# Stick-breaking attention scores from split float32r queries and keys in a two-pair ring, projection lead of three, and reordered transposes around the layer norms

A Trainium2 kernel in raw Bass, reviewed for correctness before it was run.

## The reference

~~~python
import math
import jax, jax.numpy as jnp
from jax import lax
import numpy as np
D_MODEL = 1024
BATCH = 1
SEQ = 512
DEPTH = 2
CHUNK = 64
LEFT_CHUNKS = 8
BAND_CHUNKS = LEFT_CHUNKS + 1
BAND_LEN = BAND_CHUNKS * CHUNK
HEAD_DIM = 64
MIX_A_WIDTH = D_MODEL // 2
MIX_B_WIDTH = D_MODEL - MIX_A_WIDTH
A_HEADS = MIX_A_WIDTH // HEAD_DIM
MAX_REL = 2 * CHUNK
SSM_GROUP = 16
SSM_GROUPS = MIX_B_WIDTH // SSM_GROUP
SSM_STATE = 64
DT_MIN = 1e-3
DT_MAX = 1e-1
C_WIDTH = D_MODEL
C_HEADS = C_WIDTH // HEAD_DIM
SB_BLOCK = 128
D_FF = -(-8 * D_MODEL // (3 * 256)) * 256
DEEPNORM_ALPHA = (2 * DEPTH) ** 0.25
DEEPNORM_BETA = (8 * DEPTH) ** -0.25
LN_EPS = 1e-5
N_EVEN = (DEPTH + 1) // 2
N_ODD = DEPTH // 2
EVEN_IN = 3 * MIX_A_WIDTH + MIX_B_WIDTH
ODD_IN = 3 * C_WIDTH
kernel_name = "hybrid_chunkattn_s5_stickbreak_deepnorm"
def layer_norm(x, g, b):
    xf = x.astype(jnp.float32)
    mu = jnp.mean(xf, axis=-1, keepdims=True)
    var = jnp.mean(jnp.square(xf - mu), axis=-1, keepdims=True)
    y = (xf - mu) * lax.rsqrt(var + LN_EPS) * g.astype(jnp.float32) + b.astype(jnp.float32)
    return y.astype(x.dtype)
def chunk_band_attention(q, k, v, rel_table):
    b_, s_, _ = q.shape
    n_chunks = s_ // CHUNK
    def heads(t):
        return t.reshape(b_, n_chunks, CHUNK, A_HEADS, HEAD_DIM).transpose(0, 3, 1, 2, 4)
    band = jnp.arange(n_chunks)[:, None] + jnp.arange(BAND_CHUNKS)[None, :]
    valid = jnp.repeat(band >= LEFT_CHUNKS, CHUNK, axis=1)
    q_pos = LEFT_CHUNKS * CHUNK + jnp.arange(CHUNK)
    k_pos = jnp.arange(BAND_LEN)
    rel = jnp.clip(q_pos[:, None] - k_pos[None, :], -MAX_REL, MAX_REL) + MAX_REL
    bias = rel_table[:, rel].astype(jnp.float32)
    scale = HEAD_DIM ** -0.5
    pad = ((0, 0), (LEFT_CHUNKS, 0), (0, 0), (0, 0))
    def one_sequence(args):
        qh, kh, vh = args
        kb = jnp.pad(kh, pad)[:, band].reshape(A_HEADS, n_chunks, BAND_LEN, HEAD_DIM)
        vb = jnp.pad(vh, pad)[:, band].reshape(A_HEADS, n_chunks, BAND_LEN, HEAD_DIM)
        s = jnp.einsum('hcqd,hckd->hcqk', qh, kb).astype(jnp.float32) * scale + bias[:, None]
        s = jnp.where(valid[None, :, None, :], s, -1e30)
        p = jax.nn.softmax(s, axis=-1)
        return jnp.einsum('hcqk,hckd->hcqd', p.astype(vb.dtype), vb)
    o = lax.map(one_sequence, (heads(q), heads(k), heads(v)))
    return o.transpose(0, 2, 3, 1, 4).reshape(b_, s_, MIX_A_WIDTH)
def _complex_affine_combine(e1, e2):
    a1r, a1i, b1r, b1i = e1
    a2r, a2i, b2r, b2i = e2
    ar = a2r * a1r - a2i * a1i
    ai = a2r * a1i + a2i * a1r
    br = a2r * b1r - a2i * b1i + b2r
    bi = a2r * b1i + a2i * b1r + b2i
    return (ar, ai, br, bi)
def s5_mixer(u, lam_re, lam_im, b_re, b_im, c_re, c_im, d_skip, log_dt, glu_w, glu_b):
    b_, s_, _ = u.shape
    f32 = jnp.float32
    ug = u.reshape(b_, s_, SSM_GROUPS, SSM_GROUP).astype(f32)
    dt = jnp.exp(log_dt.astype(f32))[:, None]
    lr = lam_re.astype(f32)
    li = lam_im.astype(f32)
    mag = jnp.exp(lr * dt)
    ar = mag * jnp.cos(li * dt)
    ai = mag * jnp.sin(li * dt)
    den = lr * lr + li * li
    fr = ((ar - 1.0) * lr + ai * li) / den
    fi = (ai * lr - (ar - 1.0) * li) / den
    br_, bi_ = b_re.astype(f32), b_im.astype(f32)
    bbar_r = fr[..., None] * br_ - fi[..., None] * bi_
    bbar_i = fr[..., None] * bi_ + fi[..., None] * br_
    bu_r = jnp.einsum('bsgi,gpi->sbgp', ug, bbar_r)
    bu_i = jnp.einsum('bsgi,gpi->sbgp', ug, bbar_i)
    a_r = jnp.broadcast_to(ar[None, None], (s_, 1, SSM_GROUPS, SSM_STATE))
    a_i = jnp.broadcast_to(ai[None, None], (s_, 1, SSM_GROUPS, SSM_STATE))
    _, _, x_r, x_i = lax.associative_scan(_complex_affine_combine, (a_r, a_i, bu_r, bu_i), axis=0)
    y = (jnp.einsum('sbgp,gip->bsgi', x_r, c_re.astype(f32))
         - jnp.einsum('sbgp,gip->bsgi', x_i, c_im.astype(f32))
         + d_skip.astype(f32) * ug)
    y = jax.nn.gelu(y).reshape(b_, s_, MIX_B_WIDTH)
    y = y * jax.nn.sigmoid(y @ glu_w.astype(f32) + glu_b.astype(f32))
    return y.astype(u.dtype)
def stick_breaking_attention(q, k, v):
    b_, s_, _ = q.shape
    def heads(t):
        return t.reshape(b_, s_, C_HEADS, HEAD_DIM).transpose(0, 2, 1, 3)
    qh, kh, vh = heads(q), heads(k), heads(v)
    scale = HEAD_DIM ** -0.5
    outs = []
    for blk in range(s_ // SB_BLOCK):
        t0 = blk * SB_BLOCK
        end = t0 + SB_BLOCK
        qb = qh[:, :, t0:end]
        kp = kh[:, :, :end]
        vp = vh[:, :, :end]
        z = jnp.einsum('bhqd,bhkd->bhqk', qb, kp).astype(jnp.float32) * scale
        t_idx = t0 + jnp.arange(SB_BLOCK)
        s_idx = jnp.arange(end)
        strict = s_idx[None, :] < t_idx[:, None]
        log_keep = jnp.where(strict, jax.nn.log_sigmoid(-z), 0.0)
        rev = lax.cumsum(log_keep, axis=3, reverse=True)
        after = jnp.concatenate([rev[..., 1:], jnp.zeros_like(rev[..., :1])], axis=-1)
        w = jnp.where(strict, jnp.exp(jax.nn.log_sigmoid(z) + after), 0.0)
        outs.append(jnp.einsum('bhqk,bhkd->bhqd', w.astype(vp.dtype), vp))
    o = jnp.concatenate(outs, axis=2)
    return o.transpose(0, 2, 1, 3).reshape(b_, s_, C_WIDTH)
def swiglu(x, w1, w3, w2):
    return (jax.nn.silu(x @ w1) * (x @ w3)) @ w2
def setup_inputs(seed: int = 0) -> dict:
    key = jax.random.key(seed)
    ks = jax.random.split(key, 24)
    f32 = jnp.float32
    nrm = lambda k, shape, s: jax.random.normal(k, shape, f32) * s
    x = jax.random.normal(ks[0], (BATCH, SEQ, D_MODEL), f32)
    even_w_in = nrm(ks[1], (N_EVEN, D_MODEL, EVEN_IN), D_MODEL ** -0.5)
    even_rel_bias = nrm(ks[2], (N_EVEN, A_HEADS, 2 * MAX_REL + 1), 0.1)
    n_idx = jnp.arange(SSM_STATE, dtype=f32)
    ssm_lambda_re = -0.5 + nrm(ks[3], (N_EVEN, SSM_GROUPS, SSM_STATE), 0.01)
    ssm_lambda_im = jnp.broadcast_to(math.pi * n_idx, (N_EVEN, SSM_GROUPS, SSM_STATE)).astype(f32)
    b_scale = (2 * SSM_GROUP) ** -0.5
    ssm_b_re = nrm(ks[4], (N_EVEN, SSM_GROUPS, SSM_STATE, SSM_GROUP), b_scale)
    ssm_b_im = nrm(ks[5], (N_EVEN, SSM_GROUPS, SSM_STATE, SSM_GROUP), b_scale)
    c_scale = (2 * SSM_STATE) ** -0.5
    ssm_c_re = nrm(ks[6], (N_EVEN, SSM_GROUPS, SSM_GROUP, SSM_STATE), c_scale)
    ssm_c_im = nrm(ks[7], (N_EVEN, SSM_GROUPS, SSM_GROUP, SSM_STATE), c_scale)
    ssm_d = nrm(ks[8], (N_EVEN, SSM_GROUPS, SSM_GROUP), 1.0)
    ssm_log_dt = jax.random.uniform(ks[9], (N_EVEN, SSM_GROUPS), f32, math.log(DT_MIN), math.log(DT_MAX))
    ssm_glu_w = nrm(ks[10], (N_EVEN, MIX_B_WIDTH, MIX_B_WIDTH), MIX_B_WIDTH ** -0.5)
    ssm_glu_b = nrm(ks[11], (N_EVEN, MIX_B_WIDTH), 0.01)
    even_w_out = nrm(ks[12], (N_EVEN, D_MODEL, D_MODEL), DEEPNORM_BETA * D_MODEL ** -0.5)
    odd_w_in = nrm(ks[13], (N_ODD, D_MODEL, ODD_IN), D_MODEL ** -0.5)
    odd_w_out = nrm(ks[14], (N_ODD, C_WIDTH, D_MODEL), DEEPNORM_BETA * C_WIDTH ** -0.5)
    ffn_w1 = nrm(ks[15], (DEPTH, D_MODEL, D_FF), D_MODEL ** -0.5)
    ffn_w3 = nrm(ks[16], (DEPTH, D_MODEL, D_FF), D_MODEL ** -0.5)
    ffn_w2 = nrm(ks[17], (DEPTH, D_FF, D_MODEL), DEEPNORM_BETA * D_FF ** -0.5)
    ln_mix_g = 1.0 + nrm(ks[18], (DEPTH, D_MODEL), 0.01)
    ln_mix_b = nrm(ks[19], (DEPTH, D_MODEL), 0.01)
    ln_ffn_g = 1.0 + nrm(ks[20], (DEPTH, D_MODEL), 0.01)
    ln_ffn_b = nrm(ks[21], (DEPTH, D_MODEL), 0.01)
    return {"x": x, "even_w_in": even_w_in, "even_rel_bias": even_rel_bias,
            "ssm_lambda_re": ssm_lambda_re, "ssm_lambda_im": ssm_lambda_im,
            "ssm_b_re": ssm_b_re, "ssm_b_im": ssm_b_im, "ssm_c_re": ssm_c_re, "ssm_c_im": ssm_c_im,
            "ssm_d": ssm_d, "ssm_log_dt": ssm_log_dt, "ssm_glu_w": ssm_glu_w, "ssm_glu_b": ssm_glu_b,
            "even_w_out": even_w_out, "odd_w_in": odd_w_in, "odd_w_out": odd_w_out,
            "ffn_w1": ffn_w1, "ffn_w3": ffn_w3, "ffn_w2": ffn_w2,
            "ln_mix_g": ln_mix_g, "ln_mix_b": ln_mix_b, "ln_ffn_g": ln_ffn_g, "ln_ffn_b": ln_ffn_b}
def reference(x, even_w_in, even_rel_bias, ssm_lambda_re, ssm_lambda_im, ssm_b_re, ssm_b_im,
              ssm_c_re, ssm_c_im, ssm_d, ssm_log_dt, ssm_glu_w, ssm_glu_b, even_w_out,
              odd_w_in, odd_w_out, ffn_w1, ffn_w3, ffn_w2, ln_mix_g, ln_mix_b, ln_ffn_g, ln_ffn_b):
    h = x
    for layer in range(DEPTH):
        if layer % 2 == 0:
            e = layer // 2
            proj = h @ even_w_in[e]
            qa, ka, va, ub = jnp.split(proj, [MIX_A_WIDTH, 2 * MIX_A_WIDTH, 3 * MIX_A_WIDTH], axis=-1)
            oa = chunk_band_attention(qa, ka, va, even_rel_bias[e])
            ob = s5_mixer(ub, ssm_lambda_re[e], ssm_lambda_im[e], ssm_b_re[e], ssm_b_im[e],
                          ssm_c_re[e], ssm_c_im[e], ssm_d[e], ssm_log_dt[e], ssm_glu_w[e], ssm_glu_b[e])
            mix = jnp.concatenate([oa, ob], axis=-1) @ even_w_out[e]
        else:
            o = layer // 2
            qc, kc, vc = jnp.split(h @ odd_w_in[o], 3, axis=-1)
            mix = stick_breaking_attention(qc, kc, vc) @ odd_w_out[o]
        h = layer_norm(DEEPNORM_ALPHA * h + mix, ln_mix_g[layer], ln_mix_b[layer])
        ffn = swiglu(h, ffn_w1[layer], ffn_w3[layer], ffn_w2[layer])
        h = layer_norm(DEEPNORM_ALPHA * h + ffn, ln_ffn_g[layer], ln_ffn_b[layer])
    return h
_drawn_inputs = setup_inputs
def setup_inputs(seed=0):
    import zlib
    import numpy as np
    out = dict(_drawn_inputs(seed))
    spreads = {}
    factors = {'even_rel_bias': 8.0,
     'ssm_lambda_re': 64.0,
     'ssm_lambda_im': 64.0,
     'ssm_b_re': 64.0,
     'ssm_b_im': 64.0,
     'ssm_c_re': 64.0,
     'ssm_c_im': 64.0,
     'ssm_log_dt': 64.0,
     'ssm_glu_b': 64.0,
     'ln_mix_g': 3.944,
     'ln_mix_b': 3.942,
     'ln_ffn_g': 11.864,
     'ln_ffn_b': 11.313}
    for name, (base, spread) in spreads.items():
        noise = np.random.default_rng([zlib.crc32(name.encode()), seed]).standard_normal(out[name].shape)
        drawn = base * np.exp(spread * noise) if base else spread * noise
        out[name] = __import__('jax').numpy.asarray(drawn.astype(out[name].dtype))
    for name, factor in factors.items():
        out[name] = (out[name] * factor).astype(out[name].dtype)
    return out
~~~

## The kernel before

This version passed the check below.

Parts that the change does not touch are left out, as marked.

~~~python
import math
from contextlib import ExitStack
import numpy as np
import concourse.bass as bass
from concourse import mybir
P = 128
D = 1024
S = 512
KT = D // P
NT = S // P
DFF = 2816
FT = DFF // P
WA = 512
AT = WA // P
HD = 64
A_HEADS = WA // HD
C_HEADS = D // HD
CHUNK = 64
MAX_REL = 2 * CHUNK
NREL = 2 * MAX_REL + 1
G, GI, PS = 32, 16, 64
PAIRS = G // 2
GQ = G // AT
PQ = PAIRS // AT
L = P // GI
NC = S // L
ALPHA = 4.0 ** 0.25
EPS = 1e-5
QSCALE = HD ** -0.5
MASKED = -1e30
WB = 1024
RAW = 3
WS = 5
TAIL = 4
ALU = mybir.AluOpType
ACT = mybir.ActivationFunctionType
F32 = mybir.dt.float32
F32R = mybir.dt.float32r
AX = mybir.AxisListType
# ... lines 40 to 42 left out
ROUNDER = 1.5 * 2.0 ** 23
PI_BELOW = 3.1415925
TRI = {0: 0, 1: 512, 3: 896, 2: 1024}
TRI_W = 1280
def build(nc, x, even_w_in, rel, lam_re, lam_im, b_re, b_im, c_re, c_im, d_skip, log_dt, glu_w, glu_b,
# ... lines 48 to 63 left out
    GLU = len(blocks)
    for b in range(2):
        blocks.append(glu_w[0][:, b * 256:(b + 1) * 256].rearrange("(k p) n -> p k n", p=P))
    EOUT = len(blocks)
    for k in range(KT):
        row_tiles(ewo, k * P, 0, D)
    FFN = [len(blocks), 0]
# ... lines 71 to 78 left out
    OV = len(blocks)
    for k in range(KT):
        row_tiles(owi, k * P, 2 * D, D)
    OQK = len(blocks)
# ... lines 83 to 85 left out
    OOUT = len(blocks)
# ... lines 87 to 89 left out
    NBLK = len(blocks)
    ctx = ExitStack()
    with ctx:
        base = 16512
        fence = ctx.enter_context(nc.sbuf_tensor("fence", [P, (229344 - base) // 4], F32))
        at = [base]
        def put(name, shape, dt=F32, off=None):
            o = at[0] if off is None else off
            t = nc.alloc_sbuf_tensor_at(name, shape, dt, offset=o)
# ... lines 99 to 166 left out
        pw = even("pw", [P, 3, PAIRS, L + 1])
        par = even("par", [P, 7, PAIRS])
        ph = even("ph", [P, 2, 2, PAIRS])
        dd = even("dd", [GI, G, GI])
        kept = even("kept", [P, 2, S])
        t4 = [sg[:, i // 2, (i % 2) * 256:(i % 2 + 1) * 256] for i in range(4)]
        pl, o = put("pl", [PAIRS, 24, P], F32, g_region)
        reltab, o = put("reltab", [A_HEADS, NREL], F32, o)
        relext, o = put("relext", [A_HEADS, 5 * P], F32, o)
        dt2, o = put("dt2", [PAIRS, 2], F32, o)
        assert o <= g_region + 2 * 4 * AT * S
        cdr, o = put("cdr", [P, AT, 2, PS], F32, g_region + 2 * 4 * AT * S)
        cdi, o = put("cdi", [P, AT, 2, PS], F32, o)
        yhi, o = put("yhi", [P, AT, S], F32R, g_region)
        ylo, o = put("ylo", [P, AT, S], F32R, o)
        oq, o = put("oq", [P, KT, S], F32, g_region)
        ok, o = put("ok", [P, KT, S], F32, o)
        ov, o = put("ov", [P, NT, D], F32, o)
        lg, o = put("lg", [P, TRI_W], F32, o)
        sp, o = put("sp", [P, TRI_W], F32, o)
        sphi, o = put("sphi", [P, TRI_W], F32R, o)
        splo, o = put("splo", [P, TRI_W], F32R, o)
        wt, o = put("wt", [P, 3, TRI_W], F32, o)
        assert o <= g_region + 2 * 4 * FT * S, o - g_region
        ps = ctx.enter_context(nc.psum_tensor("ps", [P, 8, S], F32))
        psf = ps[:].rearrange("p b n -> p (b n)")
        u_dram = nc.dram_tensor("u_scratch", (AT, P, S), F32, kind="Internal").ap()
        y_dram = nc.dram_tensor("y_scratch", (AT, P, S), F32, kind="Internal").ap()
        rel_dram = nc.dram_tensor("rel_scratch", (A_HEADS, 5 * P), F32, kind="Internal").ap()
        def sem(name):
            return ctx.enter_context(nc.semaphore(name))
        w_landed = [sem(f"w_landed{i}") for i in range(RAW)]
        w_hi, w_lo, w_used = sem("w_hi"), sem("w_lo"), sem("w_used")
        x_landed = [sem(f"x_landed{i}") for i in range(NT)]
        lam_landed, b_landed, c_landed, rel_landed, glub_landed, d_landed = (
            sem(n) for n in ("lam_landed", "b_landed", "c_landed", "rel_landed", "glub_landed", "d_landed"))
        const_ready, const_zero = sem("const_ready"), sem("const_zero")
        turned, x_hi, x_ready = sem("turned"), sem("x_hi"), sem("x_ready")
        proj_out, v_out = sem("proj_out"), sem("v_out")
        dt_ready, m_ready, mag_ready, arg_ready, trig_ready = (
            sem(n) for n in ("dt_ready", "m_ready", "mag_ready", "arg_ready", "trig_ready"))
        pl_ready, pl_turned, par_read, c_turned, par_out = (
            sem(n) for n in ("pl_ready", "pl_turned", "par_read", "c_turned", "par_out"))
        u_stored, y_stored = sem("u_stored"), sem("y_stored")
        u_landed = [sem(f"u_landed{i}") for i in range(AT)]
        y_landed = [sem(f"y_landed{i}") for i in range(AT)]
        toep_landed = sem("toep_landed")
        wn_ready, cx_ready, gk_ready, xs_ready = (
            sem(n) for n in ("wn_ready", "cx_ready", "gk_ready", "xs_ready"))
        ssm_done = sem("ssm_done")
        ssm_out = [sem(f"ssm_out{i}") for i in range(2)]
        tables_ready, pool_self = sem("tables_ready"), sem("pool_self")
        relext_ready, rel_stored = sem("relext_ready"), sem("rel_stored")
        bias_landed = [sem(f"bias_landed{i}") for i in range(2)]
        s_done, s_biased, s_negmax, s_exp, p_ready, pt_done, pt_out, pv_done, ao_hi, ao_out = (
            sem(n) for n in ("s_done", "s_biased", "s_negmax", "s_exp", "p_ready", "pt_done", "pt_out",
                             "pv_done", "ao_hi", "ao_out"))
        ao_kept = sem("ao_kept")
        y_gelu, y_hi, y_ready, glu_done, glu_sig, ob_ready, ob_hi, mix_b = (
            sem(n) for n in ("y_gelu", "y_hi", "y_ready", "glu_done", "glu_sig", "ob_ready", "ob_hi", "mix_b"))
        acc_done, var_ready, std_ready, rstd_ready, scaled, h_ready, h_last, lnp_landed, h_landed = (
            sem(n) for n in ("acc_done", "var_ready", "std_ready", "rstd_ready", "scaled", "h_ready", "h_last",
                             "lnp_landed", "h_landed"))
        silu_ready, g_ready, g_hi, g_lo = (sem(n) for n in ("silu_ready", "g_ready", "g_hi", "g_lo"))
        ov_out, oqk_out = sem("ov_out"), sem("oqk_out")
        z_done, l_ready, z_read, sp_raw, sp_masked, sp_hi, sp_lo, r_done, lw_ready, w_exp, w_ready, opv_done, o_out = (
            sem(n) for n in ("z_done", "l_ready", "z_read", "sp_raw", "sp_masked", "sp_hi", "sp_lo", "r_done", "lw_ready",
                             "w_exp", "w_ready", "opv_done", "o_out"))
        omix_hi, omix = sem("omix_hi"), sem("omix")
        dve_self, act_self = sem("dve_self"), sem("act_self")
        out_stored = sem("out_stored")
        ITEMS = [(hd, i) for hd in range(A_HEADS) for i in range(NT)]
        TICKS = len(ITEMS) + NT - 1
        STEPS = 7
        SSM_BANK = (7, 5)
        def ssm_steps(n):
            after = [(n // STEPS - 1, 5), (n // STEPS - 1, 6)] if n % STEPS == 0 else []
            now = [(n // STEPS, n % STEPS)] if n % STEPS < 5 else []
            return [(q, st) for q, st in after + now if 0 <= q < AT]
        def ssm_read(q, st):
            k = STEPS * q + st
            return ssm_out[k % 2], k // 2 + 1
        X_USED = 24
        def qk_of(n):
            return n // 4 + 2 if n % 4 == 3 and n // 4 + 2 < 2 * AT else None
        block = ctx.enter_context(nc.Block())
        @block.sync
        def _(sp_):
            eng = nc.sync
            issued = [0]
            def weights_upto(n):
                while issued[0] < min(n, NBLK):
                    b = issued[0]
                    if b >= RAW:
                        sp_.wait_ge(w_lo, b - RAW + 1)
                    src = blocks[b]
                    dst = raw[:, b % RAW, :].rearrange("p (k n) -> p k n", k=src.shape[1])
                    eng.dma_start(dst, src).then_inc(w_landed[b % RAW], 16)
                    issued[0] += 1
            xt = x[0].rearrange("(t p) d -> t p d", p=P)
            eng.dma_start(pl[:, 7, :], lam_re[0].rearrange("(a b) p -> a (b p)", b=2)).then_inc(lam_landed, 16)
# ... lines 268 to 281 left out
            eng.dma_start(dd[:].rearrange("i g j -> i (g j)"),
                          d_skip[0].rearrange("g j -> (g j)").partition_broadcast(GI)).then_inc(d_landed, 16)
            eng.dma_start(glub[:], glu_b[0].rearrange("(t p) -> p t", p=P), allow_slow_non_contiguous=True).then_inc(glub_landed, 16)
            weights_upto(5)
            for q in range(AT):
# ... lines 287 to 360 left out
        def _(pool):
# ... lines 362 to 373 left out
            split = [0]
            def lower_upto(n):
                while split[0] < min(n, NBLK):
                    b = split[0]
                    pool.wait_ge(w_hi, b + 1)
                    eng.tensor_tensor(wlo[:, b % WS, :], raw[:, b % RAW, :], whi[:, b % WS, :].bitcast(F32),
                                      ALU.subtract).then_inc(w_lo, 1)
                    split[0] += 1
            def mask(t, signal):
# ... lines 383 to 409 left out
            def build_out(q):
# ... lines 411 to 413 left out
                for half in range(2):
# ... lines 415 to 420 left out
                    sum_of_products(cxr[:, :, lo:lo + n], c_r, a_r, c_i, a_i, ALU.add, cx_ready,
                                    4 * q + 2 * half + 1)
                    sum_of_products(cxi[:, :, lo:lo + n], c_r, a_n, c_i, a_r, ALU.add, cx_ready,
                                    4 * q + 2 * half + 2)
            lower_upto(2 * AT + 2)
            pool.wait_ge(tables_ready, 1)
            build_in(0)
            lower_upto(2 * AT + 3)
            build_out(0)
            lower_upto(2 * AT + 6)
            for n in range(TICKS):
                if n % STEPS == 2 and n // STEPS + 1 < AT:
                    build_in(n // STEPS + 1)
                if n and n % STEPS == 0 and n // STEPS < AT:
                    build_out(n // STEPS)
                if qk_of(n) is not None:
                    lower_upto(2 * AT + qk_of(n) + 5)
            def norm(n, f):
                lower_upto(f + 1)
                for t in range(NT - 1):
                    if t == NT - 2:
                        lower_upto(f + 2)
                    pool.wait_ge(scaled, (NT - 1) * n + t + 1)
                    if t == 0:
                        pool.wait_ge(lnp_landed, 32 * (n + 1))
                    eng.tensor_tensor(h[:, t, :], h[:, t, :], lnp[:, 1, :], ALU.add).then_inc(h_ready, 1)
            norm(0, FFN[0])
            norm(1, OV)
            lower_upto(OQK + WS)
            for hd in range(C_HEADS + 1):
                lower_upto(OQK + min(hd, C_HEADS - 1) + WS)
                if hd < C_HEADS:
                    pool.wait_ge(sp_raw, hd + 1)
                    mask(sp, sp_masked)
                if hd:
                    pool.wait_ge(w_exp, hd)
                    mask(wt[:, (hd - 1) % 3], w_ready)
            norm(2, FFN[1])
            norm(3, NBLK)
        @block.scalar
        def _(act):
            eng = nc.scalar
            rounded = [0]
            own = [0]
            def upper_upto(n):
                while rounded[0] <= min(n, NBLK - 1):
                    b = rounded[0]
                    act.wait_ge(w_landed[b % RAW], 16 * (b // RAW + 1))
                    if b >= WS:
                        act.wait_ge(w_used, b - WS + 1)
                    eng.copy(whi[:, b % WS, :], raw[:, b % RAW, :]).then_inc(w_hi, 1)
                    rounded[0] += 1
            def link(ins):
                own[0] += 1
                ins.then_inc(act_self, 1)
                act.wait_ge(act_self, own[0])
            def upper_x(n, t):
                act.wait_ge(turned, NT * n + t + 1)
                eng.copy(xhi[:, :, t * P:(t + 1) * P],
                         psf[:, 2 * t * S:2 * (t + 1) * S].rearrange("p (k n) -> p k n", k=KT)).then_inc(x_hi, 1)
            act.wait_ge(lam_landed, 48)
            eng.activation(dt2[:], dt2[:], ACT.Exp).then_inc(dt_ready, 1)
# ... lines 483 to 491 left out
            def project_out(n, dst, scale=None):
                act.wait_ge(w_used, (n if n < AT else n + 4) + 1)
                src = ps[:, 4 + n % 2 if n < AT else 6 if n == AT + 1 else 4, :]
                if dst is None:
# ... lines 496 to 512 left out
            for t in range(NT):
                eng.copy(v[:, t, :], ps[:, t, :]).then_inc(v_out, 1)
            def ssm_outs(steps):
                for q, s in steps:
                    k = STEPS * q + s
                    bank = ps[:, SSM_BANK[k % 2], :]
                    if s in (0, 1):
                        act.wait_ge(ssm_done, k + 1)
                        eng.copy((winr, wini)[s][:].rearrange("p a n -> p (a n)"), bank).then_inc(ssm_out[k % 2], 1)
                    if s in (5, 6):
                        act.wait_ge(ssm_done, k + 1)
                        if q:
                            act.wait_ge(y_stored, 16 * q)
                        eng.copy(y8[:].rearrange("p (a b) c -> p a b c", b=2)[:, :, s - 5, :],
                                 bank[:, 0:PQ * NC].rearrange("p (a c) -> p a c", c=NC)).then_inc(ssm_out[k % 2], 1)
            def qk_out(n):
                if n % 2 == 0:
                    project_out(AT + n, qT[:, n // 2, :].rearrange("p (t n) -> p t n", n=P)[:, :, ::-1], QSCALE)
# ... lines 531 to 551 left out
            def pair_keep(j):
                act.wait_ge(pv_done, 2 * j + 2)
                eng.copy(kept[:, j, :], ps[:, 6, :]).then_inc(ao_kept, 1)
            def pair_upper(j):
                if j < 2:
# ... lines 557 to 559 left out
                act.wait_ge(w_used, GLU)
                eng.copy(xhi[:, j, :], kept[:, j, :] if j < 2 else ps[:, 6, :]).then_inc(ao_hi, 1)
            upper_upto(2 * AT + 6)
            for n in range(TICKS):
# ... lines 564 to 580 left out
            for q in range(AT):
                act.wait_ge(y_gelu, q + 1)
                if q == 0:
                    act.wait_ge(pv_done, A_HEADS)
                eng.copy(yhi[:, q, :], yT[:, q].rearrange("p t c -> p (t c)")).then_inc(y_hi, 1)
            act.wait_ge(glub_landed, 16)
            for m in range(AT):
                if m % 2:
                    act.wait_ge(w_used, GLU + m // 2 + 1)
                else:
                    act.wait_ge(glu_done, m // 2 + 1)
                if m >= 2:
                    act.wait_ge(ob_ready, m - 1)
                eng.activation(sg[:, m % 2, :], ps[:, 4 + m % 2, :], ACT.Sigmoid,
                               bias=glub[:, m:m + 1]).then_inc(glu_sig, 1)
                act.wait_ge(ob_ready, m + 1)
                eng.copy(xhi[:, AT + m, :].rearrange("p (c t) -> p c t", t=L),
                         gt[:, m % 2, :].rearrange("p (t c) -> p c t", t=L)).then_inc(ob_hi, 1)
            def norm(n, f):
                def std(t):
                    act.wait_ge(var_ready, NT * n + t + 1)
                    eng.activation(lns[:, t, 1:2], lns[:, t, 0:1], ACT.Sqrt).then_inc(std_ready, 1)
                for t in range(NT - 1):
                    std(t)
                    act.wait_ge(rstd_ready, (NT - 1) * n + t + 1)
                    eng.mul(h[:, t, :], h[:, t, :], lns[:, t, 2:3]).then_inc(scaled, 1)
                    if n < 3 and t:
                        upper_x(n + 1, t - 1)
                upper_upto(f + 3)
                std(NT - 1)
                if n < 3:
                    upper_upto(f + 4)
                    upper_x(n + 1, 2)
                    upper_x(n + 1, 3)
            def product(first, nk):
                for k in range(nk):
                    upper_upto(first + k)
            def ffn(layer):
                f = FFN[layer]
                for m in range(FT):
                    upper_upto(f + 2 * m + 4)
                    c = layer * FT + m
                    act.wait_ge(w_used, f + 2 * m + 1)
# ... lines 624 to 627 left out
                    act.wait_ge(g_ready, c + 1)
                    eng.copy(ghi[:, m, :], gt[:, m % 2, :]).then_inc(g_hi, 1)
                product(f + 2 * FT, FT)
            product(EOUT, KT)
# ... lines 632 to 636 left out
            product(OV, KT)
            upper_upto(OQK + 3)
            act.wait_ge(w_used, OV + KT)
            for t in range(NT):
                eng.copy(ov[:, t, :], psf[:, 2 * t * S:2 * (t + 1) * S]).then_inc(ov_out, 1)
            def stick_logs(hd):
                act.wait_ge(z_done, hd + 1)
                if hd:
                    act.wait_ge(z_read, hd)
                link(eng.activation(lg[:], psf[:, 0:TRI_W], ACT.Abs))
                link(eng.activation(lg[:], lg[:], ACT.Exp, scale=-1.0))
                eng.activation(lg[:], lg[:], ACT.Ln, bias=1.0).then_inc(l_ready, 1)
            def stick_upper(hd):
                act.wait_ge(sp_masked, NT * (hd + 1))
                if hd:
                    act.wait_ge(r_done, hd)
                eng.copy(sphi[:], sp[:]).then_inc(sp_hi, 1)
            def stick_exp(hd):
                act.wait_ge(lw_ready, hd + 1)
                eng.activation(wt[:, hd % 3], wt[:, hd % 3], ACT.Exp).then_inc(w_exp, 1)
            def oqk_outs(n):
                upper_upto(OQK + n + 4)
                act.wait_ge(w_used, OQK + n + 1)
                if n % 2 == 0:
                    eng.mul(oq[:, n // 2, :], ps[:, 6, :], QSCALE).then_inc(oqk_out, 1)
                else:
                    eng.copy(ok[:, n // 2, :], ps[:, 6, :]).then_inc(oqk_out, 1)
            def pair_out(j):
                act.wait_ge(opv_done, 2 * j + 2)
                eng.copy(oq[:, j, :], ps[:, 7, :]).then_inc(o_out, 1)
            def mix_upper(j):
                act.wait_ge(o_out, j + 1)
                eng.copy(xhi[:, j, :], oq[:, j, :]).then_inc(omix_hi, 1)
            eng.preload_act_table_set("natural_log_exp_and_others")
            for n in range(2):
                oqk_outs(n)
            stick_logs(0)
            for hd in range(C_HEADS):
                stick_upper(hd)
                if hd + 2 < C_HEADS:
                    oqk_outs(hd + 2)
                if hd + 1 < C_HEADS:
                    stick_logs(hd + 1)
                if hd and hd % 2 == 0:
                    pair_out(hd // 2 - 1)
                stick_exp(hd)
            for j in range(KT - 1):
                mix_upper(j)
            pair_out(KT - 1)
            mix_upper(KT - 1)
            upper_upto(OOUT + 2)
            product(OOUT, KT)
            upper_upto(FFN[1])
            norm(2, FFN[1])
            ffn(1)
            norm(3, NBLK)
        @block.vector
        def _(dve):
# ... lines 695 to 706 left out
            def lower_x(n, t):
                dve.wait_ge(x_hi, NT * n + t + 1)
                cols = slice(t * P, (t + 1) * P)
                tt(xlo[:, :, cols], psf[:, 2 * t * S:2 * (t + 1) * S].rearrange("p (k n) -> p k n", k=KT),
                   xhi[:, :, cols].bitcast(F32), ALU.subtract).then_inc(x_ready, 1)
            def products4(a_r, a_i, b_r, b_i, n, shape):
                v4 = [t[:, 0:n] if len(shape) == 1 else
# ... lines 714 to 830 left out
            link(eng.memset(decay[:], 0.0))
            def rotate(q, part):
                pq = slice(q * PQ, (q + 1) * PQ)
                fr_, fi_ = phr[:, pq], phi[:, pq]
# ... lines 835 to 837 left out
                if part == 0:
# ... lines 839 to 844 left out
                    count(tt(zin_r[:], v4[0], v4[1], ALU.add))
                    tt(zin_i[:], v4[3], v4[2], ALU.subtract).then_inc(ssm_out[k % 2], 1)
                if part == 1:
                    dve.wait_ge(*ssm_read(q, 2))
# ... lines 849 to 851 left out
                if part == 2:
                    settle()
                    v4 = products4(zr[:], zi[:], fr_, fi_, PQ * NC, (PQ, NC))
                    tt(xsr[:, :, 1:], v4[0], v4[1], ALU.subtract).then_inc(xs_ready, 1)
                    tt(xsi[:, :, 1:], v4[2], v4[3], ALU.add).then_inc(xs_ready, 1)
            def ssm_vector(n):
# ... lines 858 to 892 left out
            def pair_lower(j):
                dve.wait_ge(ao_hi, j + 1)
                tt(xlo[:, j, :], kept[:, j, :] if j < 2 else ps[:, 6, :], xhi[:, j, :].bitcast(F32), ALU.subtract).then_inc(ao_out, 1)
            for n in range(TICKS):
                if n < len(ITEMS):
# ... lines 898 to 904 left out
            for q in range(AT):
                dve.wait_ge(y_hi, q + 1)
                tt(ylo[:, q, :], yT[:, q].rearrange("p t c -> p (t c)"), yhi[:, q, :].bitcast(F32),
                   ALU.subtract).then_inc(y_ready, 1)
            for m in range(AT):
                dve.wait_ge(glu_sig, m + 1)
# ... lines 911 to 913 left out
                tt(xlo[:, AT + m, :].rearrange("p (c t) -> p c t", t=L),
                   gt[:, m % 2, :].rearrange("p (t c) -> p c t", t=L),
                   xhi[:, AT + m, :].rearrange("p (c t) -> p c t", t=L).bitcast(F32), ALU.subtract).then_inc(mix_b, 1)
            def norm(n):
                dve.wait_ge(lnp_landed, 32 * (n + 1))
# ... lines 919 to 948 left out
            def ffn(layer):
                for m in range(FT):
# ... lines 951 to 956 left out
                    dve.wait_ge(g_hi, c + 1)
                    tt(glo[:, m, :], gt[:, m % 2, :], ghi[:, m, :].bitcast(F32), ALU.subtract).then_inc(g_lo, 1)
            dve.wait_ge(h_landed, 16 * NT)
            norm(0)
            ffn(0)
            norm(1)
            def stick_plus(hd):
                dve.wait_ge(l_ready, hd + 1)
                if hd:
                    dve.wait_ge(sp_lo, hd)
                eng.scalar_tensor_tensor(out=sp[:], in0=psf[:, 0:TRI_W], scalar=0.0, in1=lg[:], op0=ALU.max,
                                         op1=ALU.add).then_inc(sp_raw, 1)
                if hd >= 3:
                    dve.wait_ge(opv_done, hd - 2)
                eng.scalar_tensor_tensor(out=wt[:, hd % 3], in0=psf[:, 0:TRI_W], scalar=0.0, in1=lg[:],
                                         op0=ALU.min, op1=ALU.subtract).then_inc(z_read, 1)
            def stick_lower(hd):
                dve.wait_ge(sp_hi, hd + 1)
                tt(splo[:], sp[:], sphi[:].bitcast(F32), ALU.subtract).then_inc(sp_lo, 1)
            def stick_weight(hd):
                dve.wait_ge(r_done, hd + 1)
                dve.wait_ge(z_read, hd + 1)
                tt(wt[:, hd % 3], wt[:, hd % 3], psf[:, 3 * S:3 * S + TRI_W], ALU.subtract).then_inc(lw_ready, 1)
            stick_plus(0)
            for hd in range(C_HEADS):
                stick_lower(hd)
                if hd + 1 < C_HEADS:
                    stick_plus(hd + 1)
                stick_weight(hd)
            for j in range(KT):
                dve.wait_ge(omix_hi, j + 1)
                tt(xlo[:, j, :], oq[:, j, :], xhi[:, j, :].bitcast(F32), ALU.subtract).then_inc(omix, 1)
            norm(2)
            ffn(1)
            norm(3)
        @block.tensor
        def _(pe):
            eng = nc.tensor
            def three(o_, w_hi_, w_lo_, x_hi_, x_lo_, start, stop):
                eng.matmul(o_, w_hi_, x_hi_, start=start, stop=False)
                eng.matmul(o_, w_hi_, x_lo_, start=False, stop=False)
                return eng.matmul(o_, w_lo_, x_hi_, start=False, stop=stop)
            def feature_major(b, o_, hi, lo, nk=KT, col=0, cols=P):
                pe.wait_ge(w_lo, b + 1)
                wh = whi[:, b % WS, :].rearrange("p (k n) -> p k n", k=nk)
                wl = wlo[:, b % WS, :].rearrange("p (k n) -> p k n", k=nk)
                c = slice(col, col + P)
                for k in range(nk):
                    mm = three(o_, wh[:, k, c], wl[:, k, c], hi[:, k, :], lo[:, k, :], k == 0, k == nk - 1)
                return mm
            def token_rows(b, k, r, width, hi, lo, t, bank, n_half, start, stop):
                c = slice(t * P, (t + 1) * P)
                for half in range(n_half):
                    w = slice(r * width + half * S, r * width + half * S + S)
                    o_ = ps[:, bank + half, :]
                    eng.matmul(o_, hi[:, k, c], whi[:, b % WS, w], start=start, stop=False)
                    eng.matmul(o_, hi[:, k, c], wlo[:, b % WS, w], start=False, stop=False)
                    mm = eng.matmul(o_, lo[:, k, c], whi[:, b % WS, w], start=False, stop=stop)
                return mm
            def turn(n, t):
# ... lines 1017 to 1020 left out
            def turn_normed(n, t):
                if t < NT - 1:
                    pe.wait_ge(h_ready, (NT - 1) * (n - 1) + t + 1)
                else:
                    pe.wait_ge(h_last, n)
                turn(n, t)
            def token_major(first, nk, hi, lo, norm_n, ready=None, order=(0, 1, 2, 3), before=None):
                for k in range(nk - TAIL):
                    pe.wait_ge(w_lo, first + k + 1)
                    if ready:
                        ready(k)
                    for t in order:
                        if k == 0 and before:
                            before(t)
                        mm = token_rows(first + k, k, 0, D, hi, lo, t, 2 * t, 2, k == 0, False)
                    mm.then_inc(w_used, 1)
                for t in range(NT):
                    for k in range(nk - TAIL, nk):
                        if t == 0:
                            pe.wait_ge(w_lo, first + k + 1)
                            if ready:
                                ready(k)
                        mm = token_rows(first + k, k, 0, D, hi, lo, t, 2 * t, 2, False, k == nk - 1)
                        if t == NT - 1 and k < nk - 1:
                            mm.then_inc(w_used, 1)
                        if t >= 2 and k == nk - TAIL + 5 - t - 1 and norm_n < 3:
                            turn_normed(norm_n + 1, t - 2)
                    if t < NT - 1:
                        mm.then_inc(acc_done, 1)
                mm.then_inc(w_used, 1)
                return mm
            pe.wait_ge(const_ready, 5)
            for t in range(NT):
                pe.wait_ge(x_landed[t], 16)
                turn(0, t)
            pe.wait_ge(x_ready, NT)
            def project(n, b):
                if n >= 2:
                    pe.wait_ge(proj_out, n - 1)
                mm = feature_major(b, ps[:, 4 + n % 2, :], xhi, xlo)
                mm.then_inc(w_used, 1)
            project(0, 0)
# ... lines 1063 to 1076 left out
            for b in range(4):
# ... lines 1078 to 1082 left out
                mm.then_inc(w_used, 1)
            def qk_part(n, part):
                b = 2 * AT + n
                if part == 0:
                    pe.wait_ge(proj_out, 3 if n == 0 else AT + n if n > 1 else 1)
                    pe.wait_ge(w_lo, b + 1)
                for k in (2 * part, 2 * part + 1):
# ... lines 1090 to 1144 left out
            def scores(n):
# ... lines 1146 to 1151 left out
                eng.matmul(ps[:, n % 2, 0:(i + 1) * P], qT[rows, hd // 2, i * P:(i + 1) * P],
                           kT[rows, hd // 2, 0:(i + 1) * P], start=True, stop=True).then_inc(s_done, 1)
            def turn_probs(n):
                hd, i = ITEMS[n]
# ... lines 1156 to 1183 left out
            for m in range(AT):
# ... lines 1185 to 1187 left out
                mm = feature_major(b, ps[:, 4 + m % 2, :], yhi, ylo, nk=AT, col=(m % 2) * P)
                mm.then_inc(w_used if m % 2 else glu_done, 1)
            pe.wait_ge(ao_out, A_HEADS // 2)
            def mix_ready(k):
# ... lines 1192 to 1206 left out
            def ffn(layer):
                f = FFN[layer]
                def half_unit(m, part):
                    b = f + 2 * m + part
                    wh = whi[:, b % WS, :].rearrange("p (k n) -> p k n", k=KT)
# ... lines 1212 to 1223 left out
                for m in range(2, FT):
                    c = layer * FT + m
                    for part in range(2):
                        b = f + 2 * m + part
                        if part == 0:
                            pe.wait_ge(g_ready, c - 1)
                        mm = feature_major(b, ps[:, 2 * (m % 2) + part, :], xhi, xlo)
                        mm.then_inc(w_used, 1)
                def ready(k):
# ... lines 1233 to 1238 left out
            def v_part(k):
                def run(half):
                    if half == 0:
                        pe.wait_ge(w_lo, OV + k + 1)
                    for t in (2 * half, 2 * half + 1):
                        mm = token_rows(OV + k, k, 0, D, xhi, xlo, t, 2 * t, 2, k == 0, k == KT - 1)
                    if half:
                        mm.then_inc(w_used, 1)
                return run
            overlapped(2, [v_part(k) for k in range(KT // 2)])
            for k in range(KT // 2, KT):
                for half in range(2):
                    v_part(k)(half)
            pe.wait_ge(ov_out, NT)
            def oqk(n):
                if n:
                    pe.wait_ge(oqk_out, n)
                b = OQK + n
                mm = feature_major(b, ps[:, 6, :], xhi, xlo)
                mm.then_inc(w_used, 1)
            def stick_scores(hd):
                rows = slice((hd % 2) * HD, (hd % 2 + 1) * HD)
                j_ = hd // 2
                pe.wait_ge(oqk_out, 2 * j_ + 2)
                if hd:
                    pe.wait_ge(z_read, hd)
                for j in range(NT):
                    mm = eng.matmul(psf[:, TRI[j]:TRI[j] + (NT - j) * P], ok[rows, j_, j * P:(j + 1) * P],
                                    oq[rows, j_, j * P:S], start=True, stop=True)
                mm.then_inc(z_done, 1)
            def stick_sums(hd):
                pe.wait_ge(sp_lo, hd + 1)
                if hd:
                    pe.wait_ge(lw_ready, hd)
                for j in range(NT):
                    for j2 in range(j, NT):
                        o_ = psf[:, 3 * S + TRI[j] + (j2 - j) * P:3 * S + TRI[j] + (NT - j) * P]
                        cols = slice(TRI[j2], TRI[j2] + (NT - j2) * P)
                        w = tri if j2 == j else ones
                        eng.matmul(o_, w[:], sphi[:, cols], start=(j2 == j), stop=False)
                        mm = eng.matmul(o_, w[:], splo[:, cols], start=False, stop=(j2 == NT - 1))
                mm.then_inc(r_done, 1)
            def stick_out(hd):
                rows = slice((hd % 2) * HD, (hd % 2 + 1) * HD)
                pe.wait_ge(w_ready, NT * (hd + 1))
                if hd >= 2 and hd % 2 == 0:
                    pe.wait_ge(o_out, hd // 2)
                for j in range(NT):
                    mm = eng.matmul(ps[rows, 7, j * P:S], ov[:, j, hd * HD:(hd + 1) * HD],
                                    wt[:, hd % 3, TRI[j]:TRI[j] + (NT - j) * P], start=(j == 0), stop=(j == NT - 1))
                mm.then_inc(opv_done, 1)
            oqk(0)
            oqk(1)
            pe.wait_ge(const_ready, 6)
            stick_scores(0)
            for hd in range(C_HEADS):
                if hd + 2 < C_HEADS:
                    oqk(hd + 2)
                if hd + 1 < C_HEADS:
                    stick_scores(hd + 1)
                stick_sums(hd)
                if hd:
                    stick_out(hd - 1)
            stick_out(C_HEADS - 1)
            pe.wait_ge(omix, KT)
            token_major(OOUT, KT, xhi, xlo, 2)
            ffn(1)
_INS = ["x", "even_w_in", "even_rel_bias", "ssm_lambda_re", "ssm_lambda_im", "ssm_b_re", "ssm_b_im", "ssm_c_re",
        "ssm_c_im", "ssm_d", "ssm_log_dt", "ssm_glu_w", "ssm_glu_b", "even_w_out", "odd_w_in", "odd_w_out",
        "ffn_w1", "ffn_w3", "ffn_w2", "ln_mix_g", "ln_mix_b", "ln_ffn_g", "ln_ffn_b"]
def kernel(**inputs):
    import concourse.bacc as _bacc
    from concourse.bass_utils import run_bass_kernel_spmd as _run
    nc = _bacc.Bacc("TRN2", target_bir_lowering=False, num_devices=1)
    arrays, args = {}, []
    for name in _INS:
        a = np.ascontiguousarray(inputs[name])
        arrays[f"in_{name}"] = a
        args.append(nc.dram_tensor(f"in_{name}", a.shape, mybir.dt.from_np(a.dtype), kind="ExternalInput").ap())
    out = nc.dram_tensor("out", (1, S, D), F32, kind="ExternalOutput").ap()
# ... lines 1319 to 1322 left out
~~~

## The change

The stick-breaking layer used to keep all projected queries and keys in fp32 and to form each score block with one fp32 matmul. Now each projection is split, as it leaves PSUM, into a float32r upper part (ScalarE) and a float32r remainder (VectorE), and the scores use the three-product scheme already used for the weights. Only two head pairs are held at once, attention output gets its own buffer `oatt`, and projections run `LEAD = 3` ahead of the heads. The norms also take the first two turned tiles together, before the third tile's standard deviation.

~~~diff
--- before.py
+++ after.py
@@ -178,10 +178,11 @@
         cdr, o = put("cdr", [P, AT, 2, PS], F32, g_region + 2 * 4 * AT * S)
         cdi, o = put("cdi", [P, AT, 2, PS], F32, o)
         yhi, o = put("yhi", [P, AT, S], F32R, g_region)
         ylo, o = put("ylo", [P, AT, S], F32R, o)
-        oq, o = put("oq", [P, KT, S], F32, g_region)
-        ok, o = put("ok", [P, KT, S], F32, o)
+        oatt, o = put("oatt", [P, KT, S], F32, g_region)
+        oqk_hi, o = put("oqk_hi", [P, 2, 2, S], F32R, o)
+        oqk_lo, o = put("oqk_lo", [P, 2, 2, S], F32R, o)
         ov, o = put("ov", [P, NT, D], F32, o)
         lg, o = put("lg", [P, TRI_W], F32, o)
         sp, o = put("sp", [P, TRI_W], F32, o)
         sphi, o = put("sphi", [P, TRI_W], F32R, o)
@@ -227,9 +228,9 @@
         acc_done, var_ready, std_ready, rstd_ready, scaled, h_ready, h_last, lnp_landed, h_landed = (
             sem(n) for n in ("acc_done", "var_ready", "std_ready", "rstd_ready", "scaled", "h_ready", "h_last",
                              "lnp_landed", "h_landed"))
         silu_ready, g_ready, g_hi, g_lo = (sem(n) for n in ("silu_ready", "g_ready", "g_hi", "g_lo"))
-        ov_out, oqk_out = sem("ov_out"), sem("oqk_out")
+        ov_out, qk_hi, qk_out = sem("ov_out"), sem("qk_hi"), sem("qk_out")
         z_done, l_ready, z_read, sp_raw, sp_masked, sp_hi, sp_lo, r_done, lw_ready, w_exp, w_ready, opv_done, o_out = (
             sem(n) for n in ("z_done", "l_ready", "z_read", "sp_raw", "sp_masked", "sp_hi", "sp_lo", "r_done", "lw_ready",
                              "w_exp", "w_ready", "opv_done", "o_out"))
         omix_hi, omix = sem("omix_hi"), sem("omix")
@@ -248,8 +249,9 @@
             return ssm_out[k % 2], k // 2 + 1
         X_USED = 24
         def qk_of(n):
             return n // 4 + 2 if n % 4 == 3 and n // 4 + 2 < 2 * AT else None
+        LEAD = 3
         block = ctx.enter_context(nc.Block())
         @block.sync
         def _(sp_):
             eng = nc.sync
@@ -447,9 +449,9 @@
             norm(0, FFN[0])
             norm(1, OV)
             lower_upto(OQK + WS)
             for hd in range(C_HEADS + 1):
-                lower_upto(OQK + min(hd, C_HEADS - 1) + WS)
+                lower_upto(OQK + min(hd + 1, C_HEADS - 1) + WS)
                 if hd < C_HEADS:
                     pool.wait_ge(sp_raw, hd + 1)
                     mask(sp, sp_masked)
                 if hd:
@@ -600,13 +602,14 @@
                 def std(t):
                     act.wait_ge(var_ready, NT * n + t + 1)
                     eng.activation(lns[:, t, 1:2], lns[:, t, 0:1], ACT.Sqrt).then_inc(std_ready, 1)
                 for t in range(NT - 1):
+                    if n < 3 and t == 2:
+                        upper_x(n + 1, 0)
+                        upper_x(n + 1, 1)
                     std(t)
                     act.wait_ge(rstd_ready, (NT - 1) * n + t + 1)
                     eng.mul(h[:, t, :], h[:, t, :], lns[:, t, 2:3]).then_inc(scaled, 1)
-                    if n < 3 and t:
-                        upper_x(n + 1, t - 1)
                 upper_upto(f + 3)
                 std(NT - 1)
                 if n < 3:
                     upper_upto(f + 4)
@@ -656,26 +659,29 @@
                 eng.activation(wt[:, hd % 3], wt[:, hd % 3], ACT.Exp).then_inc(w_exp, 1)
             def oqk_outs(n):
                 upper_upto(OQK + n + 4)
                 act.wait_ge(w_used, OQK + n + 1)
+                if n >= 4 and n % 2 == 0:
+                    act.wait_ge(z_done, n - 2)
+                hi = oqk_hi[:, n // 2 % 2, n % 2, :]
                 if n % 2 == 0:
-                    eng.mul(oq[:, n // 2, :], ps[:, 6, :], QSCALE).then_inc(oqk_out, 1)
+                    eng.mul(hi, ps[:, 6, :], QSCALE).then_inc(qk_hi, 1)
                 else:
-                    eng.copy(ok[:, n // 2, :], ps[:, 6, :]).then_inc(oqk_out, 1)
+                    eng.copy(hi, ps[:, 6, :]).then_inc(qk_hi, 1)
             def pair_out(j):
                 act.wait_ge(opv_done, 2 * j + 2)
-                eng.copy(oq[:, j, :], ps[:, 7, :]).then_inc(o_out, 1)
+                eng.copy(oatt[:, j, :], ps[:, 7, :]).then_inc(o_out, 1)
             def mix_upper(j):
                 act.wait_ge(o_out, j + 1)
-                eng.copy(xhi[:, j, :], oq[:, j, :]).then_inc(omix_hi, 1)
+                eng.copy(xhi[:, j, :], oatt[:, j, :]).then_inc(omix_hi, 1)
             eng.preload_act_table_set("natural_log_exp_and_others")
-            for n in range(2):
+            for n in range(LEAD):
                 oqk_outs(n)
             stick_logs(0)
             for hd in range(C_HEADS):
                 stick_upper(hd)
-                if hd + 2 < C_HEADS:
-                    oqk_outs(hd + 2)
+                if hd + LEAD < 2 * KT:
+                    oqk_outs(hd + LEAD)
                 if hd + 1 < C_HEADS:
                     stick_logs(hd + 1)
                 if hd and hd % 2 == 0:
                     pair_out(hd // 2 - 1)
@@ -976,17 +982,27 @@
             def stick_weight(hd):
                 dve.wait_ge(r_done, hd + 1)
                 dve.wait_ge(z_read, hd + 1)
                 tt(wt[:, hd % 3], wt[:, hd % 3], psf[:, 3 * S:3 * S + TRI_W], ALU.subtract).then_inc(lw_ready, 1)
+            def qk_lower(n):
+                dve.wait_ge(qk_hi, n + 1)
+                hi = oqk_hi[:, n // 2 % 2, n % 2, :].bitcast(F32)
+                lo = oqk_lo[:, n // 2 % 2, n % 2, :]
+                eng.scalar_tensor_tensor(out=lo, in0=ps[:, 6, :], scalar=QSCALE if n % 2 == 0 else 1.0, in1=hi,
+                                         op0=ALU.mult, op1=ALU.subtract).then_inc(qk_out, 1)
+            for n in range(LEAD):
+                qk_lower(n)
             stick_plus(0)
             for hd in range(C_HEADS):
                 stick_lower(hd)
+                if hd + LEAD < 2 * KT:
+                    qk_lower(hd + LEAD)
                 if hd + 1 < C_HEADS:
                     stick_plus(hd + 1)
                 stick_weight(hd)
             for j in range(KT):
                 dve.wait_ge(omix_hi, j + 1)
-                tt(xlo[:, j, :], oq[:, j, :], xhi[:, j, :].bitcast(F32), ALU.subtract).then_inc(omix, 1)
+                tt(xlo[:, j, :], oatt[:, j, :], xhi[:, j, :].bitcast(F32), ALU.subtract).then_inc(omix, 1)
             norm(2)
             ffn(1)
             norm(3)
         @block.tensor
@@ -1042,9 +1058,9 @@
                                 ready(k)
                         mm = token_rows(first + k, k, 0, D, hi, lo, t, 2 * t, 2, False, k == nk - 1)
                         if t == NT - 1 and k < nk - 1:
                             mm.then_inc(w_used, 1)
-                        if t >= 2 and k == nk - TAIL + 5 - t - 1 and norm_n < 3:
+                        if t >= 2 and k == nk - TAIL + 1 and norm_n < 3:
                             turn_normed(norm_n + 1, t - 2)
                     if t < NT - 1:
                         mm.then_inc(acc_done, 1)
                 mm.then_inc(w_used, 1)
@@ -1251,21 +1267,23 @@
                     v_part(k)(half)
             pe.wait_ge(ov_out, NT)
             def oqk(n):
                 if n:
-                    pe.wait_ge(oqk_out, n)
+                    pe.wait_ge(qk_out, n)
                 b = OQK + n
                 mm = feature_major(b, ps[:, 6, :], xhi, xlo)
                 mm.then_inc(w_used, 1)
             def stick_scores(hd):
                 rows = slice((hd % 2) * HD, (hd % 2 + 1) * HD)
                 j_ = hd // 2
-                pe.wait_ge(oqk_out, 2 * j_ + 2)
+                pe.wait_ge(qk_out, 2 * j_ + 2)
                 if hd:
                     pe.wait_ge(z_read, hd)
                 for j in range(NT):
-                    mm = eng.matmul(psf[:, TRI[j]:TRI[j] + (NT - j) * P], ok[rows, j_, j * P:(j + 1) * P],
-                                    oq[rows, j_, j * P:S], start=True, stop=True)
+                    (qh, kh), (ql, kl) = ((part[rows, j_ % 2, i, :] for i in range(2)) for part in (oqk_hi, oqk_lo))
+                    keys, queries = slice(j * P, (j + 1) * P), slice(j * P, S)
+                    mm = three(psf[:, TRI[j]:TRI[j] + (NT - j) * P], kh[:, keys], kl[:, keys], qh[:, queries],
+                               ql[:, queries], True, True)
                 mm.then_inc(z_done, 1)
             def stick_sums(hd):
                 pe.wait_ge(sp_lo, hd + 1)
                 if hd:
@@ -1286,15 +1304,15 @@
                 for j in range(NT):
                     mm = eng.matmul(ps[rows, 7, j * P:S], ov[:, j, hd * HD:(hd + 1) * HD],
                                     wt[:, hd % 3, TRI[j]:TRI[j] + (NT - j) * P], start=(j == 0), stop=(j == NT - 1))
                 mm.then_inc(opv_done, 1)
-            oqk(0)
-            oqk(1)
+            for n in range(LEAD):
+                oqk(n)
             pe.wait_ge(const_ready, 6)
             stick_scores(0)
             for hd in range(C_HEADS):
-                if hd + 2 < C_HEADS:
-                    oqk(hd + 2)
+                if hd + LEAD < 2 * KT:
+                    oqk(hd + LEAD)
                 if hd + 1 < C_HEADS:
                     stick_scores(hd + 1)
                 stick_sums(hd)
                 if hd:
~~~

## The check

The check is the build for the chip, then a run in the instruction-level simulator with its race detector on. The run must end, and the outputs must be finite and agree with the reference within bounds. The ways it can end:

A. it passes
B. a data race: two accesses to the same memory (SBUF, PSUM or DRAM) that nothing orders, a PSUM bank conflict among them
C. a semaphore race: a wait that different increments can meet, or an increment or clear that is not ordered with a wait and can change what the wait sees
D. deadlock or hang: instructions wait on each other for ever, whether the build finds the cycle, the simulator stops, or the run times out
E. NaN or inf turns up in an output or on the way
F. wrong values: finite, but they differ from the reference by more than the check allows
G. a read of memory that was never written or still holds another tile's data, or an access out of bounds
H. the build refuses the kernel: no space, an operand or instruction that the hardware rules do not allow, or a check of the builder such as low-precision accumulation
I. the chip stops the program with an error

## The review, before the run

**Space and aliasing.** `oatt` takes 16 KiB per partition, and `oqk_hi` and `oqk_lo` take 8 KiB each. That replaces 16 + 16 KiB, so `ov` and everything after it keep their offsets. The region overlays `ghi`. The first write waits on `w_used >= OQK + n + 1`, which comes after PE's last read for the first FFN. Safe.

**Bank 6.** PE writes it in `oqk(n)`. ACT reads it after `w_used`, and DVE reads it after `qk_hi >= n + 1`. PE writes it again only after `pe.wait_ge(qk_out, n)`, so both readers are finished. Safe.

**Ring reuse.** Projection n = 2j overwrites pair j-2, which serves heads n-4 and n-3. The ACT line `act.wait_ge(z_done, n - 2)` covers exactly those heads. Odd n follows in ACT order. DVE's `oqk_lo` write inherits the ordering through `qk_hi`. DVE's old reads of `oqk_hi` precede ACT's overwrite through `qk_out`, PE and `w_used`. Safe.

**Deadlock, head loop.** In trip hd, ACT's `oqk_outs(hd+3)` needs at most `z_done >= hd+1`, from scores issued in the previous trip. It rounds block OQK+hd+7, whose DMA needs `w_lo >= OQK+hd+5`. Pool has already lowered through OQK+hd+5 in trip hd, thanks to `min(hd + 1, …)`. Pool's own need, `w_hi` through OQK+hd+5, was met by `oqk_outs(hd+1)`. `stick_scores(hd+1)` needs `qk_out` of at most hd+3, already required by `oqk(hd+3)`. The tail ends at 16 increments. No cycle.

**Norm reorder.** Before `std(2)` ACT now waits for turned tiles 0 and 1. PE turns tile 0 inside t=2 and tile 1 inside t=3, needing only `h_ready` for tiles 0 and 1. ACT has already scaled those, and Pool adds them before its `lower_upto(f + 2)`. Writing `xhi` columns of tiles 0 and 1 follows PE's last read of those tiles. Safe.

**PSUM accumulation.** Key blocks j=1 and j=3 share bank 1. The Trainium skill's PSUM page says a starting matmul clears the bank's written bits but not its data. Each group of three closes before the next starts, so j=1's result survives. Safe.

**Splitting numerics.** QSCALE is 0.125, an exact power of two, so `ps*QSCALE - hi` is the right remainder. Both parts are written as F32R.

**Least trusted place: the operand unpacking in `stick_scores`.**
`(qh, kh), (ql, kl) = ((part[rows, j_ % 2, i, :] for i in range(2)) for part in (oqk_hi, oqk_lo))`

This is a generator of generators. Python exhausts the outer generator before it unpacks either inner one. The inner bodies look up `part` only when run, and they share one cell. By then `part` is `oqk_lo` for both, because only `range(2)` is evaluated early. So `qh` and `ql` are both the query remainder, and `kh` and `kl` are both the key remainder. `oqk_hi` is never read by PE.

The three products give z = 3·(k_lo·q_lo) instead of k·q. Each remainder is a rounding residue, so z is close to zero. Build, shapes and dtypes are unaffected, and the remainders are written and ordered, so no race or uninitialised read results.

With z near 0, log keep is about -0.693 and the weights become 0.5, 0.25, … back from the query, all finite. The real logits are large: `ln_ffn_g` is scaled by 11.864, so h has spread near 12. Projected q and k have similar spread, and z has a spread near 12·12·8·0.125 = 144. True weights are nearly one-hot at the latest key with positive z. The attention output is therefore of the right size but wrong, and it enters beside ALPHA·h at a visible fraction, tens of percent. The last norm and FFN do not hide that.

A 0.01, B 0.02, C 0.01, D 0.02, E 0.01, F 0.90, G 0.01, H 0.02, I 0.00.

Forecast: F

## The result

The version gave wrong values.

~~~text
output 0 (1, 512, 1024): relative error 3.297e-01 (under 2e-2 is asked for); farthest at (0, 216, 680): -0.3438282907009125 for 18.704063415527344
~~~

## The repair

A later version passed the same check. Against the failing version:

~~~diff
--- before.py
+++ after.py
@@ -1273,22 +1273,22 @@
                 mm = feature_major(b, ps[:, 6, :], xhi, xlo)
                 mm.then_inc(w_used, 1)
             def stick_scores(hd):
                 rows = slice((hd % 2) * HD, (hd % 2 + 1) * HD)
                 j_ = hd // 2
                 pe.wait_ge(qk_out, 2 * j_ + 2)
                 if hd:
                     pe.wait_ge(z_read, hd)
                 for j in range(NT):
-                    (qh, kh), (ql, kl) = ((part[rows, j_ % 2, i, :] for i in range(2)) for part in (oqk_hi, oqk_lo))
                     keys, queries = slice(j * P, (j + 1) * P), slice(j * P, S)
-                    mm = three(psf[:, TRI[j]:TRI[j] + (NT - j) * P], kh[:, keys], kl[:, keys], qh[:, queries],
-                               ql[:, queries], True, True)
+                    mm = three(psf[:, TRI[j]:TRI[j] + (NT - j) * P],
+                               oqk_hi[rows, j_ % 2, 1, keys], oqk_lo[rows, j_ % 2, 1, keys],
+                               oqk_hi[rows, j_ % 2, 0, queries], oqk_lo[rows, j_ % 2, 0, queries], True, True)
                 mm.then_inc(z_done, 1)
             def stick_sums(hd):
                 pe.wait_ge(sp_lo, hd + 1)
                 if hd:
                     pe.wait_ge(lw_ready, hd)
                 for j in range(NT):
                     for j2 in range(j, NT):
                         o_ = psf[:, 3 * S + TRI[j] + (j2 - j) * P:3 * S + TRI[j] + (NT - j) * P]
                         cols = slice(TRI[j2], TRI[j2] + (NT - j2) * P)
~~~

## Why

The fault is one line in `stick_scores`, which chooses the four operands of the score product:

`(qh, kh), (ql, kl) = ((part[rows, j_ % 2, i, :] for i in range(2)) for part in (oqk_hi, oqk_lo))`

The right side is a generator that yields generators. To unpack into two targets, Python first drains the outer generator, which sets `part` to `oqk_hi`, then to `oqk_lo`, and ends. Only then does it unpack the inner generators. An inner generator evaluates `range(2)` when it is made, but looks up `part` only when it runs.

Both inner generators share the one variable `part`, which by then is `oqk_lo`. So `qh` and `ql` are the same query remainder, and `kh` and `kl` the same key remainder. TensorE is never given `oqk_hi`.

`three` then adds `w_hi_`·`x_hi_`, `w_hi_`·`x_lo_` and `w_lo_`·`x_hi_`. With all four operands taken from `oqk_lo`, the score is three times key remainder times query remainder. The remainders are what `qk_lower` leaves after subtracting the rounded upper part, so they are small and z is close to zero for every head and every pair of tokens.

For z near 0, log keep and log sigmoid(z) are both near -0.693. The weights for the keys just before a query then become about 0.5, 0.25, 0.125 and so on, whatever the content.

In the reference, `ln_ffn_g` is scaled by 11.864. The hidden state therefore has a spread near 12, projected queries and keys have a similar spread, and z has a spread near 12·12·8·0.125 = 144. The true weights depend strongly on content. The attention output is finite but belongs to the wrong keys, and it passes on through `odd_w_out`, two norms and the FFN. The check reports `relative error 3.297e-01 (under 2e-2 is asked for)`.

No other kind of failure comes first. `oqk_lo` has the right shape and dtype, it is fully written, and its writes are ordered before the reads by `pe.wait_ge(qk_out, 2 * j_ + 2)`. The builder and the race detector see a legal program.

The repair deletes the unpacking line and names each operand where it is used: `oqk_hi[rows, j_ % 2, 1, keys], oqk_lo[rows, j_ % 2, 1, keys],` for the keys, and the same two buffers with index 0 and `queries` for the queries. Rows, ring slot, index order (0 for query, 1 for key) and column slices are as before. The only thing that changes in the emitted instructions is that `oqk_hi` takes its place as the upper part.

This cures the fault. The `keys, queries` line is unchanged; it now stands first in the loop body because the line above it is gone.

The repair touches nothing else and passed. The two-pair ring, `LEAD = 3`, `qk_lower`, Pool's `lower_upto` change, the norm reorder and the moved `turn_normed` are therefore not what failed this check. Making the inner generators lists would bind `part` in time and should also work (not run).

The evidence does not show the intermediate scores. It also does not explain the particular element at (0, 216, 680), where -0.34 stands for 18.70, beyond its lying in the affected output.

## On a chip

The fault would do the same harm on a chip. The wrong buffer is chosen in Python while the instructions are emitted, so TensorE would multiply the remainders and return finite wrong numbers; this rests on the code alone.

## The review in hindsight

The review forecast F and named the cause. The step that decided it was reading the operand unpacking as Python executes it: "Python exhausts the outer generator before it unpacks either inner one", followed by the observation that both inner bodies share one `part`. It then asked what the wrong operands would do to z, and found z near zero and weights of 0.5, 0.25 and so on against strongly content-dependent true ones.

It also ruled out the neighbouring letters with code: `oqk_lo` is written, ordered by `qk_out`, and of the right dtype, so neither a race nor an uninitialised read comes first. Its estimate of "tens of percent", made for the share of the attention output beside ALPHA·h, is of the same order as the reported 3.297e-01.

The places it declared safe (ring reuse, bank 6, the head-loop waits, the norm reorder) stayed unchanged in the version that passed.

## What to carry to other kernels

When a kernel builder's Python picks operands through nested generators or other late-bound closures, work out what each name holds when the access pattern is built; an inner generator sees the outer loop's last value once the outer one has been drained. When a change adds a second buffer beside a first, check that the intended engine really reads both. Buffers of equal shape and dtype, whose writes are covered by the same wait, can be swapped without the build or the race detector objecting, so of the parts of the check it may be left to the comparison of values to catch it.
